# A change to a kernel

A Trainium2 kernel in raw Bass. Each change is traced through the code before it is run; then its result is given, and at the end why.

## The inputs

From the reference program:

~~~python
D_MODEL = 1024
BATCH = 1
SEQ = 256
DEPTH = 2
DEC_BATCH = 8
DEC_SEQ = 4
PAST_LEN = 2048
PAGE_SIZE = 128
N_GDN_HEADS = 4
GDN_HEAD_DIM = 128
GDN_WIDTH = N_GDN_HEADS * GDN_HEAD_DIM
GDN_CONV_WIDTH = 4
GDN_CHUNK = 64
CONF_WIDTH = D_MODEL - GDN_WIDTH
CONF_GROUPS = 4
CONF_KERNEL = 31
D_FF_DENSE = 2816
N_EXPERTS = 8
TOP_K = 2
D_FF_EXPERT = 3584
MOE_BLOCK = 128
N_DENSE_LAYERS = (DEPTH + 1) // 2
N_MOE_LAYERS = DEPTH // 2
N_MOD = 6
RMS_EPS = 1e-6
LN_EPS = 1e-5
QKV_WIDTH = 3 * GDN_WIDTH
IN_WIDTH = QKV_WIDTH + GDN_WIDTH + 2 * N_GDN_HEADS + 2 * CONF_WIDTH
kernel_name = "hybrid_gdn_conformer_adaln_moe_step"
~~~

The reference program's inputs, by name, type and shape:

~~~text
x_prompt: float32 [1, 256, 1024]
x_sample: float32 [8, 4, 1024]
c_prompt: float32 [1, 1024]
c_sample: float32 [8, 1024]
state_gdn: float32 [2, 8, 4, 128, 128]
state_gdn_conv: float32 [2, 8, 3, 1536]
state_conf_conv: float32 [2, 8, 30, 512]
w_ada: float32 [2, 1024, 6144]
b_ada: float32 [2, 6144]
g_norm1: float32 [2, 1024]
g_norm2: float32 [2, 1024]
w_in: float32 [2, 1024, 3080]
w_gdn_conv: float32 [2, 4, 1536]
a_log: float32 [2, 4]
dt_bias: float32 [2, 4]
g_gdn_out: float32 [2, 128]
w_conf_dw: float32 [2, 31, 512]
b_conf_dw: float32 [2, 512]
g_conf_ln: float32 [2, 512]
b_conf_ln: float32 [2, 512]
w_out: float32 [2, 1024, 1024]
w_ff_gate: float32 [1, 1024, 2816]
w_ff_up: float32 [1, 1024, 2816]
w_ff_down: float32 [1, 2816, 1024]
w_router: float32 [1, 1024, 8]
b_router: float32 [1, 8]
w_exp_gate: float32 [1, 8, 1024, 3584]
w_exp_up: float32 [1, 8, 1024, 3584]
w_exp_down: float32 [1, 8, 3584, 1024]
g_final: float32 [1024]
~~~

## The kernel

This version passes the check below. Parts that the changes do not touch are left out, as marked.

~~~python
from contextlib import ExitStack
import numpy as np
import concourse.bass as bass
from concourse import mybir
F32 = mybir.dt.float32
F32R = mybir.dt.float32r
I32 = mybir.dt.int32
ACT = mybir.ActivationFunctionType
ALU = mybir.AluOpType
AX = mybir.AxisListType
P = 128
D = 1024
KD = D // P
DEPTH = 2
TP, NB, TD = 256, 8, 4
TS = NB * TD
T = TP + TS
NC_ = 1 + NB
# ... lines 19 to 23 left out
MODS = 6
FT = 2816 // P
NE = 8
FC = 3584 // 512
# ... lines 28 to 32 left out
UNIT = 2048
# ... lines 34 to 52 stand in the diff
_conf = [[COL_U + c * P, COL_G + c * P] for c in range(CT)]
# ... lines 54 to 63 left out
def expert_units():
    order = []
# ... lines 66 to 71 left out
    at, out = 0, {}
# ... lines 73 to 77 left out
for _l in range(DEPTH):
# ... lines 79 to 82 left out
PCOL, NPAR = columns(_sizes)
LEVELS = [2, 4, 8, 16, 32, 64]
CCOL, NCONST = columns(
# ... lines 86 to 90 left out
def constants():
    c = np.zeros((P, NCONST), np.float32)
    def put(name, a):
        lo, _ = CCOL[name]
        c[:a.shape[0], lo:lo + a.shape[1]] = a
# ... lines 96 to 103 left out
    for s in LEVELS:
        put(f"mt{s}", low(s).T)
    put("before", i < j)
    put("iota", np.broadcast_to(j, (P, P)))
    same = (i // TD == j // TD) & (i < TS) & (j < TS)
# ... lines 109 to 115 stand in the diff
    put("one", np.ones((P, 1)))
    put("ipart", i)
    put("valid", i < TS)
    put("rank", np.broadcast_to(NE - np.tile(np.arange(NE), 3)[None, :], (P, 3 * NE)))
    put("eye8", np.eye(NE))
    return c
class Steps:
    def __init__(self, eng, sem, at=0, extra=None):
        self.eng, self.sem, self.n, self.extra = eng, sem, at, extra
# ... lines 125 to 128 left out
def later(value, it=None, per=0):
    return value if it is None else it * per + value
def program(nc, units, x_in, c_in, par_in, const_in, gdn_in, qst_in, cst_in,
            y_out, gdnp_out, gdns_out, qst_out, cst_out):
    ctx = ExitStack()
    with ctx:
        base = (nc.sbuf_base + 63) // 64 * 64
        room = nc.sbuf_usable_end - base - 64
        ctx.enter_context(nc.sbuf_tensor("arena", [P, room // 4], F32))
        cursor = [base]
        def at(name, offset, cols, dt=F32):
            return nc.alloc_sbuf_tensor_at(name, [P, cols], dt, offset=offset)
        def keep(name, cols, dt=F32):
            offset = cursor[0]
            cursor[0] = (offset + cols * 4 + 31) // 32 * 32
            assert cursor[0] <= base + room, (name, cursor[0] - base - room)
            return at(name, offset, cols, dt)
        raw = [keep(f"raw{i}", UNIT) for i in range(NRAW)]
        whi = [keep(f"whi{i}", UNIT, F32R) for i in range(NSPLIT)]
        wlo = [keep(f"wlo{i}", UNIT, F32R) for i in range(NSPLIT)]
        x = keep("x", KD * T)
        par = keep("par", NPAR)
        con = keep("con", NCONST)
# ... lines 152 to 158 stand in the diff
        posT = keep("posT", T)
        npass_i = keep("npass_i", 1, I32)
        r0 = cursor[0]
        h_hi = at("h_hi", r0, KD * T, F32R)
        h_lo = at("h_lo", r0 + 9216, KD * T, F32R)
# ... lines 164 to 170 stand in the diff
        yc = at("yc", r0 + 55296, CT * T)
# ... lines 172 to 181 left out
        S = at("S", r0 + 32768, H * P)
# ... lines 183 to 206 left out
        ps = ctx.enter_context(nc.psum_tensor("ps", [P, 8, 512], F32))
# ... lines 208 to 218 left out
        def pc(name, lo=0, n=None):
            a, b = PCOL[name]
            return par[:, a + lo:(b if n is None else a + lo + n)]
        def cc(name, rows=P, cols=None):
            a, b = CCOL[name]
            return con[0:rows, a:(b if cols is None else a + cols)]
# ... lines 225 to 232 left out
        mod3 = [m[:, :].rearrange("p (s k c) -> p s k c", s=MODS, k=KD) for m in mod]
        gain3 = [g[:, :].rearrange("p (k c) -> p k c", k=KD) for g in gain]
        sem = lambda name: ctx.enter_context(nc.semaphore(name))
# ... lines 236 to 242 stand in the diff
        tap_prompt, taps_ready, taps_summed = sem("tap_prompt"), sem("taps_ready"), sem("taps_summed")
        dve_step, act_step = sem("dve_step"), sem("act_step")
        cs_ready, cstat_ready, expa_ready = sem("cs_ready"), sem("cstat_ready"), sem("expa_ready")
        row_ready, modT_ready, mod_ready = sem("row_ready"), sem("modT_ready"), sem("mod_ready")
        x_ready, sq_ready, ss_ready, rstd_ready = sem("x_ready"), sem("sq_ready"), sem("ss_ready"), sem("rstd_ready")
        hf_ready, hhi_ready, hlo_ready = sem("hf_ready"), sem("hhi_ready"), sem("hlo_ready")
        pad_ready, ab_done, ab_copied, conv_done = sem("pad_ready"), sem("ab_done"), sem("ab_copied"), sem("conv_done")
        silu_done = sem("silu_done")
        pool_step, pconv_done, psilu_done = sem("pool_step"), sem("pconv_done"), sem("psilu_done")
        qsq_ready, qss_ready, qrs_ready, qn_ready = sem("qsq_ready"), sem("qss_ready"), sem("qrs_ready"), sem("qn_ready")
# ... lines 253 to 277 left out
        psel_ready, gx_done, gx_copied, gt_done, gw_done, hthi_ready, htlo_ready, ptsel_ready = (
            sem(n) for n in ("psel_ready", "gx_done", "gx_copied", "gt_done", "gw_done", "hthi_ready", "htlo_ready", "ptsel_ready"))
        eg_gate, eg_prod, eT_done, eahi_ready, ealo_ready = (
            sem(n) for n in ("eg_gate", "eg_prod", "eT_done", "eahi_ready", "ealo_ready"))
        yhi_ready, ylo_ready, scat_done, facc_added, pass_step = (
            sem(n) for n in ("yhi_ready", "ylo_ready", "scat_done", "facc_added", "pass_step"))
        tiles = {}
        uses, done = [0] * 4, [0]
        def place(key, bank, unit=None):
            if unit is None:
# ... lines 288 to 307 stand in the diff
        def _(sp):
# ... lines 309 to 316 stand in the diff
            for u in range(NRAW):
                load(u, u, first=True)
                if u == 1:
                    sp.dma_start(con[:, :], const_in).then_inc(con_loaded, 16)
# ... lines 321 to 331 stand in the diff
            with sp.Fori(0, n_pass) as p_:
                with sp.Fori(0, NE) as e_:
                    for k in range(PER_EXPERT):
# ... lines 335 to 337 left out
            sp.wait_ge(raw_in[U_MOE % NRAW], landed(U_MOE))
            sp.wait_ge(y_ready, 1)
            sp.dma_start(y_out[:, 0:KD * T // 2], hf[:, 0:KD * T // 2]).then_inc(y_sent, 16)
# ... lines 341 to 347 left out
        def _(pool):
# ... lines 349 to 429 left out
            pool.wait_ge(st_out, 64 * DEPTH)
# ... lines 431 to 438 left out
            pool.wait_ge(p_out, 16 * DEPTH)
# ... lines 440 to 450 stand in the diff
                return ps[0:rows, bank, 0:H * n].rearrange("p (h n) -> p h n", h=H)
            def wait_tile(key, it=None, per=0):
# ... lines 453 to 461 stand in the diff
            def norm(n):
                for d in range(KD):
                    act.wait_ge(x_ready, KD * (n - 1) + d + 1) if n else act.wait_ge(x_loaded, 16)
                    act.activation(kt(sqx[n])[:, d], x3[:, d], ACT.Square).then_inc(sq_ready, 1)
                act.wait_ge(ss_ready, n + 1)
                rsqrt(rstd[:, :], ps[:, 0 if n < 4 and n != 2 else 7, 0:T], 1.0 / D, "eps6", rstd_ready)
            def round_h(n):
                for half in range(2):
                    ks = slice(4 * half, 4 * half + 4)
                    act.wait_ge(hf_ready, 2 * n + half + 1)
                    act.activation(hi3[:, ks], hf3[:, ks], ACT.Copy).then_inc(hhi_ready, 1)
            def silu_tile(l, m):
# ... lines 474 to 479 left out
                act.activation(kt(qkv, QKV_T)[:, m, 0:TP], src[:, 0:TP], ACT.Silu)
                act.activation(seqs(kt(qkv, QKV_T)[:, m]),
                               src[:, QSAMP:QSAMP + NB * QSEG].rearrange("p (b s) -> p b s", s=QSEG)[:, :, 0:TD],
# ... lines 483 to 491 stand in the diff
                        if c:
                            ub, uu, _ = tiles[(("in", l), CONF_UNITS[c - 1], 0)]
                            act.wait_ge(bank_free[ub], uu + 1)
                        act.activation(sg[:, 0:T], ps[:, bank, 0:T], ACT.Sigmoid).then_inc(bank_free[bank], 1)
                    elif i < I_Z:
                        if i == I_QKV:
                            act.wait_ge(pads_in, 32 * (l + 1))
                        for s in range(2):
                            m = 2 * (i - I_QKV) + s
                            bank = wait_tile((("in", l), i, s))
                            act.activation(qp3[:, m, CW - 1:QSAMP], ps[:, bank, 0:TP], ACT.Copy)
                            act.activation(qp3[:, m, QSAMP:QPAD].rearrange("p (b s) -> p b s", s=QSEG)[:, :, CW - 1:QSEG],
                                           seqs(ps[:, bank]), ACT.Copy).then_inc(bank_free[bank], 1)
                    else:
                        for s in range(2):
                            bank = wait_tile((("in", l), i, s))
                            act.activation(kt(zs, H)[:, 2 * (i - I_Z) + s], ps[:, bank, 0:T], ACT.Silu)\
                                .then_inc(bank_free[bank], 1)
                    if i >= 4:
# ... lines 511 to 521 stand in the diff
            def block_start(l, b, blk_i, n):
# ... lines 523 to 566 left out
            def mixer(l):
# ... lines 568 to 630 left out
                act.activation(hi3[:, 4:8], kt(yc, CT), ACT.Copy).then_inc(mhi_ready, 1)
                square_out(l, 2, slice(TP, T))
                act.wait_ge(oss_ready, 2 * l + 2)
                rsqrt(kt(ors, H)[:, :, TP:T], ps[:, 0:8:2, 0:TS], 1.0 / P, "eps6", ors_ready)
# ... lines 635 to 670 stand in the diff
                act.wait_ge(bank_free[ub], later(uu, it, 3))
                act.activation(sg[:, (i % 2) * T:(i % 2) * T + T], ps[:, bank, 0:T], ACT.Silu).then_inc(bank_free[bank], 1)
                act.wait_ge(bank_free[ub], later(uu + 1, it, 3))
                dst = act_hi[:, i * T:(i + 1) * T] if it is None else act_hi[:, bass.ds(it * (6 * T) + i * T, T)]
                act.activation(dst, ctmp[:, (i % 2) * 316:(i % 2) * 316 + T], ACT.Copy).then_inc(ahi_ready, 1)
            act.wait_ge(st_out, 64)
            with act.Fori(0, N_UP // 6) as i:
                for c in range(6):
                    up(c, i)
# ... lines 680 to 692 stand in the diff
            act.activation(ex, lg, ACT.Exp).then_inc(lexp_ready, 1)
            for b in range(3):
                n = TS if b == 2 else P
                if b == 2:
                    act.wait_ge(pad_ready, DEPTH + 1)
                act.wait_ge(tokT_done, b + 1)
                act.activation(tok_hi[0:n, b * D:(b + 1) * D].rearrange("p (a n) -> p a n", a=2),
                               ps[0:n, 2 * b:2 * b + 2, :], ACT.Copy).then_inc(tok_hi_ready, 1)
            act.wait_ge(npass_ready, 1)
            n_pass = act.value_load(npass_i[0:1, 0:1], min_val=1, max_val=3)
            def gather(g, q, part, bank=7):
# ... lines 704 to 706 left out
                elif part < 4:
                    act.wait_ge(gt_done, g * 2 + part - 1)
                    act.activation(ht_hi[q][:, (part - 2) * 512:(part - 1) * 512], ps[:, bank, :], ACT.Copy).then_inc(hthi_ready, 1)
            with act.Fori(0, n_pass) as p_:
                for part in range(4):
                    gather(p_ * (NE + 1), 0, part, part)
                with act.Fori(0, NE // 2) as pair:
                    for q in range(2):
                        it = p_ * NE + pair * 2 + q
                        def round_hidden(c):
# ... lines 717 to 725 stand in the diff
                                if c:
                                    round_hidden(c - 1)
                            if (kind, c, half) == ("d", FC - 2, 1):
                                round_hidden(FC - 1)
# ... lines 730 to 745 stand in the diff
            def bank_heads(bank, rows, n):
                return ps[0:rows, bank, 0:H * n].rearrange("p (h n) -> p h n", h=H)
            def wait_tile(key, it=None, per=0):
# ... lines 749 to 763 stand in the diff
            def norm(n):
                l, shift = n // 2, mod3[n // 2][:, 3 * (n % 2)]
                if n:
                    dve.wait_ge(x_ready, KD * n)
                    dve.wait_ge(rstd_ready, n + 1)
# ... lines 769 to 775 stand in the diff
                    for k in range(4 * half, 4 * half + 4):
                        dve.tensor_scalar(hf3[:, k, 0:TP], sq3[:, k, 0:TP], gain3[n][:, k, 0:1], shift[:, k, 0:1],
                                          ALU.mult, ALU.add)
                    ks = slice(4 * half, 4 * half + 4)
                    sample = lambda t: t[:, ks, TP:T].rearrange("p k (b t) -> p k b t", t=TD)
                    step(dve.tensor_tensor(sample(hf3), sample(sq3), per_token(gain3[n][:, ks]), ALU.mult))
                    dve.tensor_tensor(sample(hf3), sample(hf3), per_token(shift[:, ks]), ALU.add).then_inc(hf_ready, 1)
                for half in range(2):
                    ks = slice(4 * half, 4 * half + 4)
                    dve.wait_ge(hhi_ready, 2 * n + half + 1)
                    dve.tensor_tensor(lo3[:, ks], hf3[:, ks], hi3[:, ks].bitcast(F32), ALU.subtract).then_inc(hlo_ready, 1)
# ... lines 787 to 804 left out
            def conv_tile(l, m):
                bank, use, _ = tiles[(("in", l), I_QKV + m // 2, m % 2)]
# ... lines 807 to 821 left out
                taps[0] += n
# ... lines 823 to 829 stand in the diff
                    v = i - (I_QKV + H + 1)
                    if 0 <= v < H:
                        conv_tile(l, CONV_POOL + v)
                    if i == 1:
                        copy_rates(l)
                    fill(l, taps_in(l, i))
                    if i in CONF_UNITS:
                        c = CONF_UNITS.index(i)
                        bank = wait_tile((("in", l), i, 0))
                        gb, gu, _ = tiles[(("in", l), i, 1)]
                        dve.wait_ge(bank_free[gb], gu + 1)
# ... lines 841 to 849 stand in the diff
# ... lines 850 to 1021 left out
            def add_gated(src, gate, d, read):
                tmp = stmp[d % 2].rearrange("p (b t) -> p b t", t=TD)
                step(dve.tensor_tensor(tmp, seqs(src), gate[:, d, 1:NC_].unsqueeze(2).to_broadcast([P, NB, TD]), ALU.mult))
                last = dve.scalar_tensor_tensor(x3[:, d, 0:TP], src[:, 0:TP], gate[:, d, 0:1], x3[:, d, 0:TP],
                                                ALU.mult, ALU.add)
# ... lines 1027 to 1053 stand in the diff
                    if i + 1 < H:
                        spread(l, i + 1)
# ... lines 1056 to 1062 stand in the diff
                dve.wait_ge(s, later(v, it, 6))
# ... lines 1064 to 1066 left out
                dve.wait_ge(ahi_ready, later(i + 1, it, 6))
                cols = slice(i * T, (i + 1) * T) if it is None else bass.ds(it * (6 * T) + i * T, T)
                dve.tensor_tensor(act_lo[:, cols], tmp, act_hi[:, cols].bitcast(F32), ALU.subtract).then_inc(alo_ready, 1)
            dve.wait_ge(st_out, 64)
            with dve.Fori(0, N_UP // 6) as i:
                for c in range(6):
                    up(c, i)
            for c in range(N_UP // 6 * 6, N_UP):
# ... lines 1075 to 1086 stand in the diff
            step(dve.memset(lg, 0.0))
# ... lines 1088 to 1095 left out
            dve.tensor_tensor(g3(lg), g3(lg), wide(m1), ALU.subtract).then_inc(lsub_ready, 1)
# ... lines 1097 to 1161 left out
            with dve.Fori(0, n_pass) as p_:
# ... lines 1163 to 1165 left out
                with dve.Fori(0, NE // 2) as pair:
                    for q in range(2):
                        it = p_ * NE + pair * 2 + q
                        g = p_ * (NE + 1) + pair * 2 + (q + 1)
                        def rest_hidden(c):
                            dve.wait_ge(eahi_ready, it * FC + c + 1)
# ... lines 1172 to 1183 stand in the diff
                                rest_hidden(FC - 1)
# ... lines 1185 to 1198 left out
            end = dve.snap(n_pass * (NE * KD))
# ... lines 1200 to 1207 left out
            dve.tensor_tensor(hf3, sq3, pc("gf").unsqueeze(2).to_broadcast([P, KD, T]), ALU.mult).then_inc(y_ready, 1)
        @block.tensor
        def _(pe):
            mm = pe.matmul
# ... lines 1212 to 1215 left out
            def three(out, w_hi, w_lo, x_hi, x_lo, start, stop):
# ... lines 1217 to 1237 stand in the diff
                    last = mm(ps[:, banks[i], 0:src3.shape[2]], cc("ones"), src3[:, i], start=True, stop=True)
                last.then_inc(done, 1)
            def norm(n):
                bank = 0 if n < 4 and n != 2 else 7
                if n % 2:
                    bank, use, _ = tiles[(("out", n // 2), 2, 0)]
                    pe.wait_ge(bank_free[bank], use + 1)
                for k in range(KD):
                    pe.wait_ge(sq_ready, KD * n + k + 1)
                    last = mm(ps[:, bank, 0:T], cc("ones"), kt(sqx[n])[:, k], start=(k == 0), stop=(k == KD - 1))
                last.then_inc(ss_ready, 1)
            def pair(phase, i, u, ready=None, it=None):
                pe.wait_ge(lo_split, later(u + 1, it, 6))
                for s in range(2):
                    bank, use, _ = tiles[(phase, i, s)]
                    if use:
                        pe.wait_ge(bank_free[bank], later(use, it, 3))
                    for k in range(KD):
                        if ready is not None and i == 0 and s == 0 and k % 4 == 0:
                            pe.wait_ge(ready[0], ready[1] + k // 4)
                        w = slice((s * KD + k) * P, (s * KD + k + 1) * P)
                        last = three(ps[:, bank, 0:T], whi[u % NSPLIT][:, w], wlo[u % NSPLIT][:, w], hi3[:, k], lo3[:, k],
                                     k == 0, k == KD - 1)
                    last.then_inc(unit_used if s else tile_done, 1)
# ... lines 1262 to 1317 left out
            def states_kq(l, h):
# ... lines 1319 to 1321 left out
                for b in range(NB):
                    cols = slice((h * NB + b) * 2 * TD, (h * NB + b + 1) * 2 * TD)
                    last = mm(ps[:, 4, cols], sst[h][:, b * P:(b + 1) * P], wq[:, cols], start=True, stop=True)
                if h == H - 1:
                    last.then_inc(swq_done, 1)
# ... lines 1327 to 1333 stand in the diff
                sums(kt(hf)[:, 4:8], 4, range(4, 8), qss_ready)
# ... lines 1335 to 1413 left out
                sums(kt(osq, H)[:, :, TP:T], H, range(0, 8, 2), oss_ready)
# ... lines 1415 to 1421 stand in the diff
                        bank, use, _ = tiles[(("out", l), i, s)]
                        if first:
# ... lines 1424 to 1431 left out
                        if not first:
                            last.then_inc(unit_used if s else tile_done, 1)
# ... lines 1434 to 1436 left out
                    for half in range(2):
# ... lines 1438 to 1451 stand in the diff
                for b in range(3):
                    n = TS if b == 2 else P
                    for k in range(KD):
# ... lines 1455 to 1484 stand in the diff
                if f == 0:
                    pe.wait_ge(bank_free[bank], use)
                w = slice((n % 16) * P, (n % 16 + 1) * P)
                cols = slice(f * T, (f + 1) * T)
                last = three(ps[:, bank, 0:T], whi[u % NSPLIT][:, w], wlo[u % NSPLIT][:, w], act_hi[:, cols], act_lo[:, cols],
                             f == 0, f == FT - 1)
                if n % 16 == 15:
                    last.then_inc(unit_used, 1)
# ... lines 1493 to 1502 stand in the diff
            pe.wait_ge(hf_ready, 8)
            pe.wait_ge(rstd_ready, 4)
            a, _ = PCOL["wr"]
# ... lines 1506 to 1561 left out
            with pe.Fori(0, n_pass) as p_:
                for part in range(5):
                    gather(p_ * (NE + 1), 0, part, part if part < 4 else 7)
                with pe.Fori(0, NE // 2) as pair:
                    for q in range(2):
# ... lines 1567 to 1574 left out
                        for k, (kind, c, half) in enumerate(expert_units()):
                            if (kind, half) == ("u", 0) and c:
# ... lines 1577 to 1583 stand in the diff
                                    pe.wait_ge(ealo_ready, it * FC + c + 1)
                                bank, a_hi, a_lo, first, end = 5 + half, at_hi, at_lo, c == 0, c == FC - 1
                                off = 0
                            else:
                                if c >= 2 and half == 0:
                                    pe.wait_ge(eg_gate if kind == "g" else eg_prod, it * FC + c - 1)
                                bank, first, end = (0 if kind == "g" else 2) + c % 2, half == 0, half == 1
# ... lines 1591 to 1632 left out
    pair = np.stack([w_gate[0].reshape(D, FT, P), w_up[0].reshape(D, FT, P)], 2).reshape(D, 2 * FT * P)
# ... lines 1634 to 1636 left out
    for k, (kind, c, half) in enumerate(expert_units()):
# ... lines 1638 to 1658 left out
    def put(name, a):
        lo, hi = PCOL[name]
        par[:, lo:hi] = a.reshape(P, hi - lo)
# ... lines 1662 to 1713 left out
~~~

## The check

Each version is built for the chip and then run in the instruction-level simulator with its race detector on. The run must end, and the outputs must be finite and agree with the reference within bounds. A version can fail by a data race, a semaphore race, a deadlock, NaN or inf, wrong values, a read of memory that it has not written, or a refusal by the build. The simulator fills memory that was never written with NaN and refuses most reads of bytes that still belong to an earlier tile. The race detector takes semaphore waits and drains, with what follows from them, as order. Queue order serves between TensorE's matmuls and transposes, except in the row-tile case below; on another engine it does not order a compute instruction's write after an earlier compute instruction's read, whatever the distance. It also counts as data races, when nothing orders them, two engines on one PSUM bank and 32-partition quadrant, reads included; two matmuls from different row tiles of one tiling mode into one bank and quadrant; and two Pool instructions in which different Q7 cores both read or both write the same 16 partitions, the cores being counted from each operand's start partition. A wait on an engine's compute instruction covers its earlier compute instructions. Most reads of SBUF or PSUM bytes last written under another tensor's name are refused, padding included.

## Change 1, to the kernel above

~~~diff
--- before.py
+++ after.py
@@ -34,19 +34,37 @@
 NRAW, NSPLIT, LEAD = 6, 3, 2
 N_ADA, N_IN, N_OUT, N_UP, N_DOWN = 24, 12, 4, FT, FT * KD // 16
 PER_EXPERT = FC * 6
-U_IN, U_OUT = [0, 0], [0, 0]
-U_IN[0] = N_ADA
-U_OUT[0] = U_IN[0] + N_IN + N_ADA
-U_UP = U_OUT[0] + N_OUT
-U_DOWN = U_UP + N_UP
-U_IN[1] = U_DOWN + N_DOWN
-U_OUT[1] = U_IN[1] + N_IN
-U_MOE = U_OUT[1] + N_OUT
+M_ADA = N_ADA // 2
+M_FIRST = 2 * KD // 4
+ADA_HEAD = [(0, m) for m in range(M_FIRST)]
+_rest = [(0, m) for m in range(M_FIRST, M_ADA)] + [(1, m) for m in range(M_FIRST)]
+ADA_BEHIND = [dict(zip(range(N_IN), _rest)),
+              dict(zip((0, 1, 3, 4, 6, 7, 9, 10), [(1, m) for m in range(M_FIRST, M_ADA)]))]
+SEQUENCE = [("ada", l, 2 * m + half) for l, m in ADA_HEAD for half in range(2)]
+for _l in range(DEPTH):
+    for _i in range(N_IN):
+        SEQUENCE.append(("in", _l, _i))
+        if _i in ADA_BEHIND[_l]:
+            SEQUENCE += [("ada", ADA_BEHIND[_l][_i][0], 2 * ADA_BEHIND[_l][_i][1] + half) for half in range(2)]
+    SEQUENCE += [("out", _l, _i) for _i in range(N_OUT)]
+    if _l == 0:
+        SEQUENCE += [("up", 0, _i) for _i in range(N_UP)] + [("down", 0, _i) for _i in range(N_DOWN)]
+PLACE = {key: u for u, key in enumerate(SEQUENCE)}
+U_OUT = [PLACE["out", l, 0] for l in range(DEPTH)]
+U_UP, U_DOWN, U_MOE = PLACE["up", 0, 0], PLACE["down", 0, 0], len(SEQUENCE)
 N_UNITS = U_MOE + NE * PER_EXPERT
+SPLIT_UNITS = [u for u, key in enumerate(SEQUENCE) if key[0] != "ada"]
+SPLIT_AT = {u: s for s, u in enumerate(SPLIT_UNITS)}
+ADA_AT = {u: n for n, u in enumerate(u for u, key in enumerate(SEQUENCE) if key[0] == "ada")}
+S_OUT, S_IN = [SPLIT_AT[u] for u in U_OUT], [SPLIT_AT[PLACE["in", l, 0]] for l in range(DEPTH)]
+S_UP, S_DOWN, S_MOE = SPLIT_AT[U_UP], SPLIT_AT[U_DOWN], len(SPLIT_UNITS)
+MOE_SHIFT = U_MOE - S_MOE
+def unit_of(s):
+    return SPLIT_UNITS[s] if s < S_MOE else s + MOE_SHIFT
 def in_unit(l, i):
-    return U_IN[l] + (3 * i if l == 0 else i)
+    return PLACE["in", l, i]
 def ada_unit_of(l, v):
-    return v if l == 0 else U_IN[0] + 3 * (v // 2) + 1 + v % 2
+    return PLACE["ada", l, v]
 COL_Z, COL_B, COL_U, COL_G = 1536, 2048, 2056, 2568
 I_QKV, I_Z = 2, 2 + QKV_T // 2
 CONF_UNITS = (0, 1, 10, 11)
@@ -109,7 +127,7 @@
     put("triS", same & (i <= j))
     put("afterS", same & (i > j))
     put("seqp", np.arange(TS)[:, None] // TD == np.arange(NB)[None, :])
-    put("comb", np.concatenate([np.eye(NC_), np.eye(NC_)]))
+    put("comb", np.concatenate([np.eye(P // 4, NC_)] * 4) * (i % (P // 4) < NC_))
     put("eps6", np.full((P, 1), 1e-6))
     put("eps5", np.full((P, 1), 1e-5))
     put("epsq", np.full((P, 1), P * 1e-6))
@@ -152,7 +170,7 @@
         mod = [keep(f"mod{l}", MODS * KD * NC_) for l in range(DEPTH)]
         gain = [keep(f"gain{i}", KD * NC_) for i in range(2 * DEPTH)]
         rstd = keep("rstd", T)
-        cstat = keep("cstat", KD * 2 * NC_, F32R)
+        cstat = keep("cstat", KD * P // 4)
         sg = keep("sg", 2 * T)
         ctmp = keep("ctmp", 2 * COLUMNS_IN)
         small = keep("small", 576)
@@ -164,7 +182,7 @@
         hf = at("hf", r0 + 18432, KD * T)
         sq = at("sq", r0 + 27648, KD * T)
         cs = at("cs", r0, KD * NC_)
-        modrow = [[at(f"modrow{l}_{i}", r0 + o + 2048 * i, 512) for i in range(3)] for l, o in enumerate((18432, 27648))]
+        modrow = [[at(f"modrow{t}_{i}", r0 + o + 2048 * i, 512) for i in range(3)] for t, o in enumerate((18432, 27648))]
         sqx = [at(f"sqx{n}", r0 + o, KD * T) for n, o in enumerate((9216, 18432, 0, 18432, 18432))]
         qkv = at("qkv", r0 + 36864, QKV_T * T)
         zs = at("zs", r0 + 50688, H * T)
@@ -236,7 +254,7 @@
         raw_in = [sem(f"raw_in{i}") for i in range(NRAW)]
         hi_split = sem("hi_split")
         lo_split = sem("lo_split")
-        unit_used = sem("unit_used")
+        unit_used, ada_used = sem("unit_used"), sem("ada_used")
         tile_done = sem("tile_done")
         bank_free = [sem(f"bank_free{i}") for i in range(4)]
         con_loaded, par_loaded, x_loaded, c_loaded = sem("con_loaded"), sem("par_loaded"), sem("x_loaded"), sem("c_loaded")
@@ -288,20 +306,22 @@
                 done[0] += 1
             tiles[key] = (bank, uses[bank], (tile_done, done[0]) if unit is None else (unit_used, unit + 1))
             uses[bank] += 1
-        def place_pairs(phase, unit_of, n):
+        def place_pairs(phase, first, n):
             for i in range(n):
                 place((phase, i, 0), 2 * (i % 2))
-                place((phase, i, 1), 2 * (i % 2) + 1, unit_of(i))
+                place((phase, i, 1), 2 * (i % 2) + 1, first + i)
         def place_down():
             for d in range(KD):
                 end = FT * (d + 1)
-                place(("down", d), d % 4, U_DOWN + end // 16 - 1 if end % 16 == 0 else None)
-        place_pairs(("in", 0), lambda i: in_unit(0, i), N_IN)
-        place_pairs(("out", 0), lambda i: U_OUT[0] + i, N_OUT)
-        place_pairs("up", lambda i: U_UP + i, N_UP)
+                place(("down", d), d % 4, S_DOWN + end // 16 - 1 if end % 16 == 0 else None)
+        place_pairs(("in", 0), S_IN[0], N_IN)
+        place_pairs(("out", 0), S_OUT[0], N_OUT)
+        place_pairs("up", S_UP, N_UP)
         place_down()
-        place_pairs(("in", 1), lambda i: in_unit(1, i), N_IN)
-        place_pairs(("out", 1), lambda i: U_OUT[1] + i, N_OUT)
+        place_pairs(("in", 1), S_IN[1], N_IN)
+        place_pairs(("out", 1), S_OUT[1], N_OUT)
+        first = len(ADA_HEAD) + len(ADA_BEHIND[0])
+        PAIRS_DONE = {(0, 0): len(ADA_HEAD), (0, 1): first, (1, 0): first, (1, 1): 2 * M_ADA}
         uses_at = {l: [tiles[(("in", l), N_IN - 2 + b // 2, b % 2)][1] + 1 for b in range(4)] for l in range(DEPTH)}
         block = ctx.enter_context(nc.Block())
         @block.sync
@@ -309,8 +329,11 @@
             sp.dma_start(cs[:, :], c_in).then_inc(c_loaded, 16)
             def load(u, index, it=None, per=0, first=False):
                 at_ = sp.snap(index * (P * UNIT)) if it is not None else index * (P * UNIT)
-                if not first:
-                    sp.wait_ge(lo_split, later(u - NRAW + 1, it, per))
+                before = u - NRAW
+                if not first and before in ADA_AT:
+                    sp.wait_ge(ada_used, ADA_AT[before] + 1)
+                elif not first:
+                    sp.wait_ge(lo_split, later(SPLIT_AT[before] + 1 if before < U_MOE else before - MOE_SHIFT + 1, it, per))
                 src = flat[bass.ds(at_, P * UNIT)].rearrange("(p n) -> p n", p=P)
                 sp.dma_start(raw[u % NRAW][:, :], src).then_inc(raw_in[u % NRAW], 16)
             flat = units.rearrange("u p n -> (u p n)")
@@ -321,11 +344,7 @@
                     sp.dma_start(x[:, :], x_in).then_inc(x_loaded, 16)
                 if u == 3:
                     sp.dma_start(par[:, :], par_in).then_inc(par_loaded, 16)
-            turns = U_MOE // NRAW - 1
-            with sp.Fori(0, turns) as i:
-                for u in range(NRAW, 2 * NRAW):
-                    load(u, i * NRAW + u, i, NRAW)
-            for u in range((turns + 1) * NRAW, U_MOE + NRAW):
+            for u in range(NRAW, U_MOE + NRAW):
                 load(u, u)
             sp.wait_ge(npass_ready, 1)
             n_pass = sp.value_load(npass_i[0:1, 0:1], min_val=1, max_val=3)
@@ -440,11 +459,12 @@
         @block.scalar
         def _(act):
             step = Steps(act, act_step)
-            def split_hi(u, it=None, per=0):
+            def split_hi(s, it=None, per=0):
+                u = unit_of(s)
                 act.wait_ge(raw_in[u % NRAW], later(16 * (u // NRAW + 1), it, per // NRAW * 16))
-                if u >= NSPLIT:
-                    act.wait_ge(unit_used, later(u - NSPLIT + 1, it, per))
-                act.activation(whi[u % NSPLIT][:, :], raw[u % NRAW][:, :], ACT.Copy).then_inc(hi_split, 1)
+                if s >= NSPLIT:
+                    act.wait_ge(unit_used, later(s - NSPLIT + 1, it, per))
+                act.activation(whi[s % NSPLIT][:, :], raw[u % NRAW][:, :], ACT.Copy).then_inc(hi_split, 1)
             def heads(t, rows, n):
                 return t[0:rows, 0:H * n].rearrange("p (h n) -> p h n", h=H)
             def bank_heads(bank, rows, n):
@@ -453,9 +473,10 @@
                 bank, use, (s, v) = tiles[key]
                 act.wait_ge(s, later(v, it, per))
                 return bank
-            def row_copy(l, j, bank, used, it=None):
-                act.wait_ge(unit_used, later(used, it, 6))
-                act.activation(modrow[l][j % 3][0:2 * NC_, :], ps[0:2 * NC_, bank, :], ACT.Copy).then_inc(row_ready, 1)
+            def row_copy(l, m, place, bank):
+                n = ADA_AT[ada_unit_of(l, 2 * m + 1)]
+                act.wait_ge(ada_used, n + 1)
+                act.activation(modrow[place][n // 2 % 3][:, :], ps[:, bank, :], ACT.Copy).then_inc(row_ready, 1)
             def rsqrt(out, in_, scale, eps, done):
                 step(act.activation(out, in_, ACT.Ln, bias=cc(eps), scale=scale))
                 act.activation(out, out, ACT.Exp, scale=-0.5).then_inc(done, 1)
@@ -483,9 +504,9 @@
                                ACT.Silu).then_inc(done, 1)
             def project_in(l):
                 for i in range(N_IN):
-                    split_hi(in_unit(l, i) + LEAD)
-                    if l == 0 and i:
-                        row_copy(1, i - 1, 5 + (i - 1) % 2, ada_unit_of(1, 2 * i - 1) + 1)
+                    split_hi(S_IN[l] + i + LEAD)
+                    if i - 1 in ADA_BEHIND[l]:
+                        row_copy(*ADA_BEHIND[l][i - 1], 1, 5 + (i - 1) % 2)
                     if i in CONF_UNITS:
                         c = CONF_UNITS.index(i)
                         bank = wait_tile((("in", l), i, 1))
@@ -511,11 +532,8 @@
                         silu_tile(l, i - 4)
                     if i >= 8:
                         silu_tile(l, CONV_POOL + i - 8)
-                    if l == 0:
-                        split_hi(in_unit(l, i) + 1 + LEAD)
-                        split_hi(in_unit(l, i) + 2 + LEAD)
-                if l == 0:
-                    row_copy(1, N_IN - 1, 5 + (N_IN - 1) % 2, ada_unit_of(1, 2 * N_IN - 1) + 1)
+                if N_IN - 1 in ADA_BEHIND[l]:
+                    row_copy(*ADA_BEHIND[l][N_IN - 1], 1, 5 + (N_IN - 1) % 2)
             def gate_rows(l, b, blk_i, n):
                 src = gg[0:n, blk_i * H:(blk_i + 1) * H].unsqueeze(2).to_broadcast([n, H, P])
                 act.activation(heads(blk[b]["MT"], n, P), src, ACT.Copy).then_inc(gb_ready, 1)
@@ -635,36 +653,28 @@
                 act.wait_ge(o_ready, l + 1)
                 act.activation(hi3[:, 0:4], kt(oall, H), ACT.Copy).then_inc(mhi_ready, 1)
             act.wait_ge(c_loaded, 16)
-            act.activation(cs[:, :], cs[:, :], ACT.Silu).then_inc(cs_ready, 1)
             act.wait_ge(cs_ready, 1)
-            cst3 = cstat[:, :].rearrange("p (k c) -> p k c", k=KD)
-            act.activation(cst3[:, :, 0:NC_], cs[:, :].rearrange("p (k c) -> p k c", k=KD), ACT.Copy).then_inc(cstat_ready, 1)
-            for u in range(LEAD):
-                split_hi(u)
+            act.activation(cstat[:, :].rearrange("p (k c) -> p k c", k=KD)[:, :, 0:NC_],
+                           cs[:, :].rearrange("p (k c) -> p k c", k=KD), ACT.Silu).then_inc(cstat_ready, 1)
             act.wait_ge(con_loaded, 16)
             norm(0)
             act.wait_ge(par_loaded, 16)
             for l in range(DEPTH):
                 a, _ = PCOL[f"alog{l}"]
                 act.activation(par[:, a:a + 12], par[:, a:a + 12], ACT.Exp).then_inc(expa_ready, 1)
-            def ada(c, it=None):
-                split_hi(c + LEAD, it, 6)
-                if c % 2:
-                    row_copy(0, c // 2, 4 + c // 2 % 3, c + 1, it)
-            for c in range(6):
-                ada(c)
-            with act.Fori(0, N_ADA // 6 - 1) as i:
-                for c in range(6, 12):
-                    ada(c, i)
+            for n, (l, m) in enumerate(ADA_HEAD):
+                row_copy(l, m, 0, 4 + n % 3)
+            for s in range(LEAD):
+                split_hi(s)
             round_h(0)
             project_in(0)
             mixer(0)
             for i in range(N_OUT):
-                split_hi(U_OUT[0] + i + LEAD)
+                split_hi(S_OUT[0] + i + LEAD)
             norm(1)
             round_h(1)
             def up(i, it=None):
-                split_hi(U_UP + i + LEAD, it, 6)
+                split_hi(S_UP + i + LEAD, it, 6)
                 bank, use, (s, v) = tiles[("up", i, 0)]
                 act.wait_ge(s, later(v, it, 6))
                 ub, uu, _ = tiles[("up", i, 1)]
@@ -680,13 +690,13 @@
             for c in range(N_UP // 6 * 6, N_UP):
                 up(c)
             for i in range(N_DOWN):
-                split_hi(U_DOWN + i + LEAD)
+                split_hi(S_DOWN + i + LEAD)
             norm(2)
             round_h(2)
             project_in(1)
             mixer(1)
             for i in range(N_OUT):
-                split_hi(U_OUT[1] + i + LEAD)
+                split_hi(S_OUT[1] + i + LEAD)
             norm(3)
             round_h(3)
             act.wait_ge(lsub_ready, 1)
@@ -717,9 +727,9 @@
                             act.wait_ge(eT_done, it * FC + c + 1)
                             act.activation(at_hi[:, :], ps[:, 4, :], ACT.Copy).then_inc(eahi_ready, 1)
                         for k, (kind, c, half) in enumerate(expert_units()):
-                            split_hi(U_MOE + k + LEAD, it, PER_EXPERT)
+                            split_hi(S_MOE + k + LEAD, it, PER_EXPERT)
                             if kind == "g" and half:
-                                act.wait_ge(unit_used, later(U_MOE + k + 1, it, PER_EXPERT))
+                                act.wait_ge(unit_used, later(S_MOE + k + 1, it, PER_EXPERT))
                                 if c >= 2:
                                     act.wait_ge(eg_prod, it * FC + c - 1)
                                 act.activation(sge[c % 2][:, :], ps[:, c % 2, :], ACT.Silu).then_inc(eg_gate, 1)
@@ -730,16 +740,16 @@
                             if k - 1 in GATHER_AT:
                                 gather(p_ * (NE + 1) + pair * 2 + (q + 1), 1 - q, GATHER_AT.index(k - 1))
                         act.wait_ge(scat_done, it * KD + KD)
-                        act.wait_ge(unit_used, later(U_MOE + PER_EXPERT, it, PER_EXPERT))
+                        act.wait_ge(unit_used, later(S_MOE + PER_EXPERT, it, PER_EXPERT))
                         act.activation(ye_hi[:, :].rearrange("p (a n) -> p a n", a=2), ps[:, 5:7, :], ACT.Copy,
                                        scale=pslot[q]).then_inc(yhi_ready, 1)
             norm(4)
         @block.vector
         def _(dve):
             step = Steps(dve, dve_step)
-            def split_lo(u, it=None, per=0):
-                dve.wait_ge(hi_split, later(u + 1, it, per))
-                dve.tensor_tensor(wlo[u % NSPLIT][:, :], raw[u % NRAW][:, :], whi[u % NSPLIT][:, :].bitcast(F32),
+            def split_lo(s, it=None, per=0):
+                dve.wait_ge(hi_split, later(s + 1, it, per))
+                dve.tensor_tensor(wlo[s % NSPLIT][:, :], raw[unit_of(s) % NRAW][:, :], whi[s % NSPLIT][:, :].bitcast(F32),
                                   ALU.subtract).then_inc(lo_split, 1)
             def heads(t, rows, n):
                 return t[0:rows, 0:H * n].rearrange("p (h n) -> p h n", h=H)
@@ -749,15 +759,15 @@
                 bank, use, (s, v) = tiles[key]
                 dve.wait_ge(s, later(v, it, per))
                 return bank
-            def modulation(l):
-                dve.wait_ge(modT_ready, 12 * (l + 1))
-                bias = pc(f"b_ada{l}").unsqueeze(2).to_broadcast([P, MODS * KD, NC_])
-                step(dve.tensor_tensor(mod[l][:, :].rearrange("p (k c) -> p k c", c=NC_),
-                                       ps[:, 7, 0:MODS * KD * NC_].rearrange("p (k c) -> p k c", c=NC_), bias, ALU.add))
-                for i, (s, g) in enumerate(((1, "g1"), (4, "g2"))):
-                    g9 = pc(f"{g}{l}").unsqueeze(2).to_broadcast([P, KD, NC_])
-                    last = dve.scalar_tensor_tensor(gain3[2 * l + i], mod3[l][:, s], 1.0, g9, ALU.add, ALU.mult)
-                last.then_inc(mod_ready, 1)
+            def modulation(l, second):
+                dve.wait_ge(modT_ready, PAIRS_DONE[l, second])
+                ks = slice(2 * KD, MODS * KD) if second else slice(0, 2 * KD)
+                bias = pc(f"b_ada{l}")[:, ks].unsqueeze(2).to_broadcast([P, ks.stop - ks.start, NC_])
+                step(dve.tensor_tensor(mod[l][:, :].rearrange("p (k c) -> p k c", c=NC_)[:, ks],
+                                       ps[:, 7, 0:MODS * KD * NC_].rearrange("p (k c) -> p k c", c=NC_)[:, ks], bias, ALU.add))
+                g9 = pc(f"g{1 + second}{l}").unsqueeze(2).to_broadcast([P, KD, NC_])
+                dve.scalar_tensor_tensor(gain3[2 * l + second], mod3[l][:, 1 + 3 * second], 1.0, g9, ALU.add, ALU.mult)\
+                    .then_inc(mod_ready, 1)
             def rate(n, half):
                 ks = slice(4 * half, 4 * half + 4)
                 step(dve.tensor_tensor(sq3[:, ks], x3[:, ks], rstd[:, :].unsqueeze(1).to_broadcast([P, 4, T]), ALU.mult))
@@ -769,7 +779,7 @@
                 if n % 2:
                     dve.wait_ge(p_out, 8 * (n + 1))
                     dve.wait_ge(sst_done, H * (n + 1) // 2)
-                dve.wait_ge(mod_ready, l + 1)
+                dve.wait_ge(mod_ready, n + 1)
                 for half in range(2):
                     if n:
                         rate(n, half)
@@ -823,7 +833,7 @@
             def project_in(l):
                 taps[0] = 0
                 for i in range(N_IN):
-                    split_lo(in_unit(l, i) + LEAD)
+                    split_lo(S_IN[l] + i + LEAD)
                     if i == 0:
                         dve.wait_ge(pads_in, 32 * (l + 1))
                         dve.wait_ge(pad_ready, l + 1)
@@ -841,9 +851,6 @@
                         dve.tensor_tensor(cp3[:, c, CK - 1:CSAMP], ps[:, bank, 0:TP], sg[:, 0:TP], ALU.mult)
                         dst = cp3[:, c, CSAMP:CPAD].rearrange("p (b s) -> p b s", s=CSEG)[:, :, CK - 1:CSEG]
                         dve.tensor_tensor(dst, seqs(ps[:, bank]), seqs(sg), ALU.mult).then_inc(bank_free[bank], 1)
-                    if l == 0:
-                        split_lo(in_unit(l, i) + 1 + LEAD)
-                        split_lo(in_unit(l, i) + 2 + LEAD)
             def copy_rates(l):
                 step(dve.memset(ab, 0.0))
                 dve.wait_ge(ab_done, l + 1)
@@ -1027,27 +1034,22 @@
                 if read is not None:
                     last.then_inc(read, 1)
                 dve.tensor_tensor(seqs(x3[:, d]), seqs(x3[:, d]), tmp, ALU.add).then_inc(x_ready, 1)
-            cst3 = cstat[:, :].rearrange("p (k c) -> p k c", k=KD)
-            dve.wait_ge(cstat_ready, 1)
-            dve.tensor_tensor(cst3[:, :, NC_:2 * NC_], cs[:, :].rearrange("p (k c) -> p k c", k=KD),
-                              cst3[:, :, 0:NC_].bitcast(F32), ALU.subtract).then_inc(cstat_ready, 1)
-            for u in range(LEAD):
-                split_lo(u)
+            dve.memset(cstat[:, :], 0.0).then_inc(cs_ready, 1)
             dve.wait_ge(rstd_ready, 1)
             for half in range(2):
                 rate(0, half)
-            with dve.Fori(0, N_ADA // 6) as i:
-                for c in range(6):
-                    split_lo(c + LEAD, i, 6)
             dve.wait_ge(par_loaded, 16)
-            modulation(0)
+            modulation(0, 0)
+            for s in range(LEAD):
+                split_lo(s)
             norm(0)
             project_in(0)
-            modulation(1)
+            modulation(0, 1)
+            modulation(1, 0)
             mixer(0)
             def project_out(l):
                 for i in range(N_OUT):
-                    split_lo(U_OUT[l] + i + LEAD)
+                    split_lo(S_OUT[l] + i + LEAD)
                     for s in range(2):
                         residual((("out", l), i, s), l, 2, 2 * i + s)
                     new_states(l, i)
@@ -1056,7 +1058,7 @@
             project_out(0)
             norm(1)
             def up(i, it=None):
-                split_lo(U_UP + i + LEAD, it, 6)
+                split_lo(S_UP + i + LEAD, it, 6)
                 gb, gu, _ = tiles[("up", i, 0)]
                 bank, use, (s, v) = tiles[("up", i, 1)]
                 dve.wait_ge(bank_free[gb], later(gu + 1, it, 3))
@@ -1075,12 +1077,13 @@
                 up(c)
             d = 0
             for i in range(N_DOWN):
-                split_lo(U_DOWN + i + LEAD)
+                split_lo(S_DOWN + i + LEAD)
                 while d < KD and (FT * (d + 1) - 1) // 16 == i:
                     residual(("down", d), 0, 5, d)
                     d += 1
             norm(2)
             project_in(1)
+            modulation(1, 1)
             mixer(1)
             project_out(1)
             norm(3)
@@ -1172,12 +1175,12 @@
                             dve.tensor_tensor(at_lo[:, :], ps[:, 4, :], at_hi[:, :].bitcast(F32), ALU.subtract)\
                                 .then_inc(ealo_ready, 1)
                         for k, (kind, c, half) in enumerate(expert_units()):
-                            split_lo(U_MOE + k + LEAD, it, PER_EXPERT)
+                            split_lo(S_MOE + k + LEAD, it, PER_EXPERT)
                             if kind == "g" and half and c:
                                 rest_hidden(c - 1)
                             if kind == "u" and half:
                                 dve.wait_ge(eg_gate, it * FC + c + 1)
-                                dve.wait_ge(unit_used, later(U_MOE + k + 1, it, PER_EXPERT))
+                                dve.wait_ge(unit_used, later(S_MOE + k + 1, it, PER_EXPERT))
                                 dve.tensor_tensor(ae[c % 2][:, :], ps[:, 2 + c % 2, :], sge[c % 2][:, :], ALU.mult)\
                                     .then_inc(eg_prod, 1)
                             if (kind, c, half) == ("d", FC - 2, 1):
@@ -1217,21 +1220,21 @@
                 mm(out, w_hi, x_hi, start=start, stop=False)
                 mm(out, w_hi, x_lo, start=False, stop=False)
                 return mm(out, w_lo, x_hi, start=False, stop=stop)
-            def ada_unit(u, half, bank, it=None):
-                pe.wait_ge(lo_split, later(u + 1, it, 6))
+            def ada_pair(l, m, bank):
                 cst3 = cstat[:, :].rearrange("p (k c) -> p k c", k=KD)
-                for k in range(4):
-                    for i, w in enumerate((whi, wlo)):
-                        last = mm(ps[0:2 * NC_, bank, :], cst3[:, 4 * half + k], w[u % NSPLIT][:, k * 512:(k + 1) * 512],
-                                  start=(half == 0 and k == 0 and i == 0), stop=(half == 1 and k == 3 and i == 1))
-                last.then_inc(unit_used, 1)
-            def ada_columns(l, j, rows_at, it=None):
-                pe.wait_ge(row_ready, later(rows_at, it, 3))
+                for half in range(2):
+                    u = ada_unit_of(l, 2 * m + half)
+                    pe.wait_ge(raw_in[u % NRAW], 16 * (u // NRAW + 1))
+                    for k in range(4):
+                        last = mm(ps[32 * k:32 * k + 32, bank, :], cst3[:, 4 * half + k], raw[u % NRAW][:, k * 512:(k + 1) * 512],
+                                  start=(half == 0), stop=(half == 1))
+                    last.then_inc(ada_used, 1)
+            def ada_columns(l, m, place):
+                n = ADA_AT[ada_unit_of(l, 2 * m + 1)] // 2
+                pe.wait_ge(row_ready, n + 1)
                 for q in range(4):
-                    c = (4 * j + q) * NC_
-                    cols = slice(c, c + NC_) if it is None else bass.ds(it * (12 * NC_) + c, NC_)
-                    last = mm(ps[:, 7, cols], modrow[l][j % 3][0:2 * NC_, q * P:(q + 1) * P], cc("comb", 2 * NC_),
-                              start=True, stop=True)
+                    c = (4 * m + q) * NC_
+                    last = mm(ps[:, 7, c:c + NC_], modrow[place][n % 3][:, q * P:(q + 1) * P], cc("comb"), start=True, stop=True)
                 last.then_inc(modT_ready, 1)
             def sums(src3, n, banks, done):
                 for i in range(n):
@@ -1327,7 +1330,7 @@
             def mixer(l):
                 pe.wait_ge(qsq_ready, l + 1)
                 pe.wait_ge(ab_copied, l + 1)
-                pe.wait_ge(mod_ready, DEPTH)
+                pe.wait_ge(mod_ready, 3 + l)
                 for b in range(4):
                     pe.wait_ge(bank_free[b], uses_at[l][b])
                 sums(kt(hf)[:, 0:4], 4, range(4), qss_ready)
@@ -1415,7 +1418,7 @@
                 pe.wait_ge(ors_ready, 2 * l + 2)
             def project_out(l):
                 for i in range(N_OUT):
-                    u = U_OUT[l] + i
+                    u = S_OUT[l] + i
                     pe.wait_ge(lo_split, u + 1)
                     parts = [(0, 4), (1, 4), (0, 0), (1, 0)] if i == 0 else [(0, 4), (0, 0), (1, 4), (1, 0)]
                     for s, first in parts:
@@ -1438,14 +1441,15 @@
                         last = mm(ps[:, 4 + 2 * (i % 2) + half, :], heads(blk[1]["MT"], TS, P)[:, i],
                                   vx[0:TS, half * 512:(half + 1) * 512], start=True, stop=True)
                     last.then_inc(sst_done, 1)
-            pe.wait_ge(cstat_ready, 2)
+            pe.wait_ge(cstat_ready, 1)
+            ada_pair(*ADA_HEAD[0], 4)
             pe.wait_ge(con_loaded, 16)
-            norm(0)
-            with pe.Fori(0, N_ADA // 6) as i:
-                for c in range(6):
-                    ada_unit(c, c % 2, 4 + c // 2 % 3, i)
-                    if c % 2:
-                        ada_columns(0, c // 2, c // 2 + 1, i)
+            for n in range(1, len(ADA_HEAD)):
+                ada_pair(*ADA_HEAD[n], 4 + n % 3)
+                if n == 1:
+                    norm(0)
+                ada_columns(*ADA_HEAD[n - 1], 0)
+            ada_columns(*ADA_HEAD[-1], 0)
             def token_rates(l):
                 pe.wait_ge(hf_ready, 4 * l + 2)
                 a, _ = PCOL[f"wab{l}"]
@@ -1455,30 +1459,33 @@
                         last = mm(ps[0:n, 4, 8 * b:8 * b + 8], hf3[:, k, b * P:b * P + n], par[:, a + 8 * k:a + 8 * k + 8],
                                   start=(k == 0), stop=(k == KD - 1))
                 last.then_inc(ab_done, 1)
-            for i in range(N_IN):
-                pair(("in", 0), i, in_unit(0, i), (hlo_ready, 1))
-                if i == 0:
-                    token_rates(0)
-                    pe.wait_ge(mod_ready, 1)
-                    pe.wait_ge(rstd_ready, 1)
-                else:
-                    ada_columns(1, i - 1, N_IN + i)
-                for half in range(2):
-                    ada_unit(ada_unit_of(1, 2 * i + half), half, 5 + i % 2)
-            ada_columns(1, N_IN - 1, 2 * N_IN)
+            def project_in(l):
+                for i in range(N_IN):
+                    pair(("in", l), i, S_IN[l] + i, (hlo_ready, 4 * l + 1))
+                    if i == 0:
+                        token_rates(l)
+                        pe.wait_ge(mod_ready, 1 + 2 * l)
+                        pe.wait_ge(rstd_ready, 1 + 2 * l)
+                    elif i - 1 in ADA_BEHIND[l]:
+                        ada_columns(*ADA_BEHIND[l][i - 1], 1)
+                    if i in ADA_BEHIND[l]:
+                        ada_pair(*ADA_BEHIND[l][i], 5 + i % 2)
+                if N_IN - 1 in ADA_BEHIND[l]:
+                    ada_columns(*ADA_BEHIND[l][N_IN - 1], 1)
+            project_in(0)
             mixer(0)
             project_out(0)
             norm(1)
             with pe.Fori(0, N_UP // 6) as i:
                 pe.wait_ge(hlo_ready, 4)
                 for c in range(6):
-                    pair("up", c, U_UP + c, None, i)
+                    pair("up", c, S_UP + c, None, i)
             for c in range(N_UP // 6 * 6, N_UP):
-                pair("up", c, U_UP + c)
+                pair("up", c, S_UP + c)
             pe.wait_ge(alo_ready, N_UP)
             for n in range(FT * KD):
                 d, f = divmod(n, FT)
-                u = U_DOWN + n // 16
+                u = S_DOWN + n // 16
                 bank, use, _ = tiles[("down", d)]
                 if n % 16 == 0:
                     pe.wait_ge(lo_split, u + 1)
@@ -1493,10 +1500,7 @@
                 elif f == FT - 1:
                     last.then_inc(tile_done, 1)
             norm(2)
-            for i in range(N_IN):
-                pair(("in", 1), i, in_unit(1, i), (hlo_ready, 5))
-                if i == 0:
-                    token_rates(1)
+            project_in(1)
             mixer(1)
             project_out(1)
             norm(3)
@@ -1577,7 +1581,7 @@
                                 hidden_rows(c - 1)
                             if (kind, c, half) == ("d", FC - 1, 0):
                                 hidden_rows(FC - 1)
-                            u = U_MOE + k
+                            u = S_MOE + k
                             pe.wait_ge(lo_split, later(u + 1, it, PER_EXPERT))
                             if kind == "d":
                                 if half == 0:
~~~

### Trace

1. The diff, in order.
- Unit order: `SEQUENCE` mixes "ada" units, now read raw, with split units. `M_ADA` = 12, `M_FIRST` = 4, `S_*` index split units.
- `comb`: now 128 × 9.
- `cstat`: F32, 8 × 32 columns. `modrow`: indexed by place.
- New semaphore `ada_used`; `place_pairs` in split indices; `PAIRS_DONE`.
- SP `load`: waits `ada_used` or `lo_split`; the `Fori` is unrolled.
- ACT: `split_hi(s)`, `row_copy` over 128 partitions, a new prologue, `S_*` renames.
- DVE: `split_lo(s)`, `modulation(l, second)`, `mod_ready` n+1, memset of `cstat`, `modulation(1, 1)`.
- PE: `ada_pair`, `ada_columns`, `mixer` waits `3 + l`, a new prologue, `project_in(l)` for both layers; banks 4 to 7.

2. Counts. The head has 8 ada units. `_rest` has 8 + 4 = 12 pairs, one behind each i of layer 0. Layer 1 has 8 pairs, behind i = 0,1,3,4,6,7,9,10. The total is 48 ada units, as before, so `U_MOE` = 48 + 65 = 113 and `S_MOE` = 65. `MOE_SHIFT` = 48, which divides by 6 and by 3. The host packer's lines are left out; it must take its places from `in_unit` and `ada_unit_of`.

3. Is the raw ring safe? The head fills u = 0..7. `load(6)` waits `ada_used` ≥ 1, posted by the last matmul on unit 0; matmuls complete in order. `load(14)` has before = 8, which is in(0,0), s = 0, and waits `lo_split` ≥ 1. In the expert loop before − 48 + 1 is the split count. `split_hi` waits `raw_in` at 16·(u//6+1), as does `ada_pair`. Each slot is refilled only after its reader.

4. Does the lead of 2 deadlock? In layer 0, in(0,i) is u = 8 + 3i. ACT's `split_hi(i+2)` needs unit 14 + 3i, whose `before` is in(0,i), split earlier. The SP queue first loads 12 + 3i and 13 + 3i, which wait for ada pair i−1 (units 6 + 3i, 7 + 3i). PE runs that pair in trip i−1, after `ada_columns` of pair i−2, whose `row_copy` ACT issues in its trip i−1. In layer 1 the offsets of in(1,0..11) are 0,3,6,7,10,13,14,17,20,21,24,27, then out at 28. `split_hi` for in4 (offset 10) waits ada offset 4, run in PE trip 1. in7 (17) waits offset 11, trip 4. out1 (29) in ACT trip 11 waits offset 23, trip 9, and 28 waits 22. No cycle forms.

5. `cstat`. DVE zeroes all 256 columns and posts `cs_ready`; ACT waits for it and writes columns 0:9 of each group; PE waits `cstat_ready` ≥ 1. Both semaphores now have one increment each among the printed lines. `cs` is only read, by the Silu; `h_hi` overwrites r0 later on the same engine behind `hf_ready`, which follows from PE's `cstat_ready` wait.

6. `ada_pair` values. lhsT is 128 × 32, rhs 128 × 512, both F32, output `ps[32k:32k+32, bank]`. The Trainium skill's "TensorE: Matmul & The Clock Gate" allows an output at partitions 0, 32, 64 or 96 as a column tile. All four share row tile 0. The Trainium skill's "PSUM — Partial Sum Buffer" states that a start clears bits per bank and quadrant, so the four groups are independent. Quadrant k holds chunk k plus chunk 4+k; rows 9..31 get zeros, so `row_copy` reads 128 written partitions. `comb` has a one at row 32k + j, column j, so `ada_columns` sums the four quadrants. The broadcast (128,9) × (128,1) fits 9 columns.

7. Head banks. Pairs use banks 4, 5, 6, 4. `ada_pair(3)` rewrites bank 4 after `ada_columns(1)` waited `row_ready` ≥ 2, covering copy 0. Copy 3 writes `modrow[0][0]` after `ada_used` ≥ 8, from a matmul issued behind `ada_columns(0)`. `norm(0)` uses bank 0: ACT squares, PE sums after pair 1, ACT's rsqrt, then `row_copy` 0; no circular wait. `hf` overlays `modrow[0]` and is written after `mod_ready` ≥ 1, behind `modT_ready` ≥ 4.

8. Banks 5 and 6 behind the projections. Layer 0: pair i+2 reuses the bank after `ada_columns` of pair i+1 waited for its copy. Layer 1 banks: 5,6,6,5,5,6,6,5. Pair 3 (bank 6) follows `ada_columns` of pair 1 in trip 2; pair 6 follows that of pair 4 in trip 5. Indices n run 4..15, then 16..23, and ACT copies in that order, so `row_ready` ≥ n+1 names the right copy. `modrow[1]` slot n % 3 is rewritten after `ada_used` of pair n, issued behind the columns of n−3.

9. Bank 7, layer 0. DVE's `modulation(0, 0)` reads columns 0:144 after `modT_ready` ≥ 4. The next PE write, trip 1, follows `mod_ready` ≥ 1. Layer 0's m = 4..11 fill columns 144:432 and layer 1's m = 0..3 fill 0:144; both reads wait for 16. Each matmul has `start=True`, which leaves other columns' data intact. PE's `mixer(0)` waits `mod_ready` ≥ 3, the third increment.

10. Bank 7, layer 1. `norm(2)` sums into bank 7 and ACT reads it. PE waits `rstd_ready` ≥ 3 before the first `ada_columns`. Columns 144:432 are rewritten, `modulation(1, 1)` waits 24, and `mixer(1)` waits `mod_ready` ≥ 4. DVE's `norm(n)` waits 1, 2, 3, 4, all met by then. Section 2 of `mod[l]`, the first gate, is written in the second call, before `project_out(l)`.

11. New overlay: `modrow[1]` at r0 + 27648 covers `sq` during `project_in(1)`. Who read `sq` last? DVE's `norm(2)`, ending in the writes that post `hf_ready` 6. PE waits for 6 in `token_rates(1)`, then runs `ada_pair`, and ACT's copy waits `ada_used`. `sqx[2]` sits at r0 and `sqx[3]` at 18432. The next printed use of `sq`, `rate(3)`, writes before it reads. Its order after PE's reads comes from `modT_ready` ≥ 24. The buffers of lines 172 to 206, `S` apart, are left out; layer 0 already held this overlay through the same `project_in` code.

12. Banks 5 and 6 before layer 1. Their earlier readers, `new_states(0, i)`, are left out. DVE issued them before `norm(2)`, and PE's wait on `hf_ready` covers earlier DVE work. `spread` in `project_out(1)` follows `mixer(1)`, after the last `row_ready` wait.

13. Removed blocks. DVE's split loop carried only `hi_split` waits. ACT's extra `split_hi` calls carried `raw_in` and `unit_used` waits, now counted on split units: `unit_used` ≥ s−2 matches `place(..., first + i)`. SBUF grows by (256 − 144) · 4 = 448 bytes; the total cannot be formed.

14. Weighing. No printed line gives a fault. The riskiest new access is ACT's write of `modrow[1]` over `sq` in layer 1, closed by `pe.wait_ge(hf_ready, 4 * l + 2)` ahead of `ada_pair`; next is the bank 7 write, closed by `pe.wait_ge(rstd_ready, 1 + 2 * l)`. What remains open lies in unprinted lines: the packer's order, the arena limit and the Pool engine's waits. The version is expected to pass.

Verdict before the run: it passes the check (chance of passing: 66 in 100).

### Result

The version passed the check. It also gave the right result on a Trainium2 chip.

## Why change 1 passed

A near version failed with a data race:

~~~text
PsumBankConflict: PSUM bank conflict (core 0): DVE READ(ps) and the earlier PE WRITE(ps) both use PSUM bank 7, partitions 0-31, and nothing orders them: the earlier instruction is PE instruction #788 and engine DVE is only synchronized with PE instructions through #784.
Prior Instruction I-6273 :  PE Matmult out=[dt.float32@ps_set+3683:[[4096, 128], [1, 9]]] in=[dt.float32@con_63_set+2056:[[2104, 128], [1, 9]], dt.float32@modrow1_2_87_set+384:[[512, 128], [1, 128]]] start_tensor_calc=True stop_tensor_calc=True tile_size=(128, 128) tile_position=(0, 0)  update:S[modT_ready]++1
[cut]
~~~

From that version to this one:

~~~diff
--- before.py
+++ after.py
@@ -321,7 +321,6 @@
         place_pairs(("in", 1), S_IN[1], N_IN)
         place_pairs(("out", 1), S_OUT[1], N_OUT)
-        order = [(l, m) for _, l, m in sorted((u, l, v // 2) for (kind, l, v), u in PLACE.items() if kind == "ada" and v % 2)]
-        PAIRS_DONE = {(l, second): 1 + max(n for n, (l_, m) in enumerate(order) if l_ == l and (m >= M_FIRST) == bool(second))
-                      for l in range(DEPTH) for second in range(2)}
+        first = len(ADA_HEAD) + len(ADA_BEHIND[0])
+        PAIRS_DONE = {(0, 0): len(ADA_HEAD), (0, 1): first, (1, 0): first, (1, 1): 2 * M_ADA}
         uses_at = {l: [tiles[(("in", l), N_IN - 2 + b // 2, b % 2)][1] + 1 for b in range(4)] for l in range(DEPTH)}
         block = ctx.enter_context(nc.Block())
~~~

The weakest place is PSUM bank 7 during `project_in(0)`. PE's `ada_columns` writes two groups there in a row: layer 0's m = 4..11 (pairs 4..11 in order, columns 144:432), then layer 1's m = 0..3 (pairs 12..15, columns 0:144). DVE's `modulation(0, 1)` reads only the first group, so its data is ready at `modT_ready` = 12.

The near version computed `PAIRS_DONE[0, 1]` as 1 + 11 = 12. Of the four later pairs, 14 and 15 could then still be writing the bank; DVE's `project_in(0)` had already waited for the tiles of in(0,11), which PE computes after the columns of pairs 12 and 13. The message shows this: a DVE read and a PE write on bank 7, partitions 0-31, the write reading `modrow1_2` at offset 384 (q = 3) and updating `modT_ready`. Slot 2 among pairs 12..15 is pair 14 (14 % 3 = 2), so the pair is likely `modulation(0, 1)` against layer 1's m = 2, columns 99:108.

The rule is in the Trainium skill's "PSUM — Partial Sum Buffer": two engines on one bank and quadrant collide even at different addresses. The message agrees. This version sets `first = len(ADA_HEAD) + len(ADA_BEHIND[0])` = 4 + 12 = 16 for both (0, 1) and (1, 0), so `dve.wait_ge(modT_ready, PAIRS_DONE[l, second])` holds both reads until the last write of that phase. The earlier kernel was protected by `modT_ready` ≥ `12 * (l + 1)`, which covered every write before each read.

The trace in hindsight. The forecast was right. Step 9 decided it: "both reads wait for 16" is the line that the near version lacked, though the step did not say that disjoint columns of one bank would still collide, and step 14 ranked the `modrow[1]` overlay and the `rstd_ready` wait above it. One detail of step 4 is false: at i = 11 `split_hi(i+2)` is out(0,1), unit 45 and not 14 + 3i = 47, and its `before` is unit 39, the first half of the ada pair behind in(0,10), which PE runs in trip 10, so the conclusion that no cycle forms still holds. Steps 2, 11, 12 and 13 rested on left-out lines: the packer's order, the buffers at r0, `new_states`, and the arena total. The pass settles those doubts and the one on the Pool engine's waits: the build found room, the race detector found nothing unordered, and the values agreed.

To carry over. When work that fills one PSUM bank is split into groups and a DVE or ACT read of one group is given its own semaphore count, check that the count covers every matmul that can write that bank before the next wait on the reader, not only the matmuls of the columns read.
